# A change to a kernel

A Trainium2 kernel in raw Bass. Each change is traced through the code before it is run; then its result is given, and at the end why.

## The inputs

From the reference program:

~~~python
D_MODEL = 1024
BATCH = 1
SEQ = 256
DEPTH = 2
N_MIXERS = 2
N_HEADS = 16
HEAD_DIM = D_MODEL // N_HEADS
MOBA_BLOCK = 256
MOBA_TOPK = 3
Q_CHUNK = 32
ROPE_THETA = 10000.0
CONV_WIDTH = 3
D_FF = 2816
RMS_EPS = 1e-6
NEG_INF = -1e30
N_CONV_LAYERS = (DEPTH + 1) // 2
N_ATTN_LAYERS = DEPTH // 2
POOL_WINDOWS = (2, 4, 8, 16)
POOL_GROUP = D_MODEL // 8
POOL_WIDTH = POOL_GROUP * len(POOL_WINDOWS)
SSM_D_INNER = D_MODEL
SSM_HEAD_DIM = 64
SSM_HEADS = SSM_D_INNER // SSM_HEAD_DIM
SSM_GROUPS = 2
SSM_STATE = 128
SSM_CONV = 4
SSM_CHUNK = 128
SSM_CONV_DIM = SSM_D_INNER + 2 * SSM_GROUPS * SSM_STATE
EVEN_IN = POOL_WIDTH + SSM_D_INNER + SSM_CONV_DIM + SSM_HEADS
EVEN_MIX = POOL_WIDTH + SSM_D_INNER
FOX_HEADS = 8
FOX_HEAD_DIM = 64
FOX_WIDTH = FOX_HEADS * FOX_HEAD_DIM
MLA_HEADS = 8
MLA_NOPE = 64
MLA_ROPE = 32
MLA_V = 64
MLA_Q_RANK = 512
MLA_KV_RANK = 256
ODD_IN = 3 * FOX_WIDTH + FOX_HEADS + MLA_Q_RANK + MLA_KV_RANK + MLA_ROPE
ATTN_BLOCK = 128
LN_EPS = 1e-5
def setup_inputs(seed=0):
    out = dict(first_inputs(seed))
    for name, value in second_inputs(seed + 1).items():
        if name != "x":
            out[name + "_2"] = value
    return out
def setup_inputs(seed=0):
    import zlib
    import numpy as np
    out = dict(_drawn_inputs(seed))
    spreads = {}
    factors = {'ffn_norm': 3.149,
     'pool_scale_2': 3.271,
     'conv_b_2': 8.0,
     'q_norm_w_2': 8.0,
     'kv_norm_w_2': 8.0,
     'fgate_b_2': 36.136}
    for name, (base, spread) in spreads.items():
        noise = np.random.default_rng([zlib.crc32(name.encode()), seed]).standard_normal(out[name].shape)
        drawn = base * np.exp(spread * noise) if base else spread * noise
        out[name] = __import__('jax').numpy.asarray(drawn.astype(out[name].dtype))
    for name, factor in factors.items():
        out[name] = (out[name] * factor).astype(out[name].dtype)
    return out
~~~

## The kernel

This version passes the check below. Parts that the changes do not touch are left out, as marked.

~~~python
import itertools
from contextlib import ExitStack
import numpy as np
import concourse.bass as bass
from concourse import mybir
F32 = mybir.dt.float32
F32R = mybir.dt.float32r
ACT = mybir.ActivationFunctionType
ALU = mybir.AluOpType
AX_X = mybir.AxisListType.X
D, S, FF = 1024, 256, 2816
CW = 2048
# ... lines 13 to 16 left out
    def f(stage, name, layer, c0, n=256, pad=None):
# ... lines 18 to 37 left out
        for part in range(3):
# ... lines 39 to 65 left out
CHUNKS = {}
for _i, _p in enumerate(PLAN):
    CHUNKS.setdefault(_p[0], []).append(_i)
PER = {stage: PLAN[c[0]][6] for stage, c in CHUNKS.items()}
KTS = {stage: len(c) * PER[stage] for stage, c in CHUNKS.items()}
HEADED = ("ffn0", "ffn1", "ffn2", "ffn3")
LAST = {stage: 3 if stage == "down3" else 2 for stage in PER}
# ... lines 73 to 83 left out
CST = {}
# ... lines 85 to 89 left out
NCST = _n
# ... lines 91 to 113 left out
ALPHA = float((2 * 2) ** 0.25)
# ... lines 115 to 154 left out
def mixed_steps(text, f_stage, b):
    steps, stage = [], None
    for word in text.split():
# ... lines 158 to 161 left out
        elif word == "+":
            steps.append(("pump",))
        elif word in ("+h", "+l"):
            steps.append(({"+h": "pump_hi", "+l": "pump_lo"}[word],))
        elif word == "head":
            steps += head_steps(stage, b - 1)
        elif word == "headturn":
            steps.append(("headturn", stage, 1))
        elif word == "end":
            steps += [s for s in end_steps(stage, b) if s not in steps]
        elif name == "t":
            steps.append(("t", stage) + numbers)
        elif name in ("e", "g"):
            steps.append(("part", stage, 0, "eg".index(name)) + numbers)
        elif name == "f":
            steps.append(("f", f_stage) + numbers)
        else:
            steps.append((name,) + numbers)
    return steps
def end_steps(stage, b):
    kts = range(KTS[stage] - LAST[stage] * PER[stage], KTS[stage])
    out = []
    if 5 <= b < 8:
        for t, j in ((0, 0), (0, 1), (1, 0)):
            out += [("part", stage, t, j, kt) for kt in kts] + [("add", b, t, j)]
            if (t, j) == (0, 1):
                out += [("mean", b, 0), ("centre", b, 0, 0), ("centre", b, 0, 1), ("stats", b, 0)]
# ... lines 189 to 219 stand in the diff
    out += [("pump",), ("pump",)] + [("lsq", 0, 0)] * (h == "cq")
    out += [("t", stage, kt, 1) for kt in range(4)] + [("pump",)]
    if h in HEADED:
        out.append(("headturn", h, 0))
    out += [("t", stage, kt, 1) for kt in range(4, 8)]
    if h in HEADED:
        out.append(("evict", h, 1))
    elif h == "z0":
        out += [("dtin", 1), ("zsilu", 0, 1)]
    return out + [("pump_lo",)]
def ffn_steps(q, b):
# ... lines 231 to 244 left out
    for kt in range(22 - 2 * LAST[f"down{q}"]):
        out += [("t", f"down{q}", kt, 0), ("t", f"down{q}", kt, 1)] + [("pump",)] * (kt % 2)
    return out + end_steps(f"down{q}", b)
def all_steps():
    out = [("warmup", WARM_START), ("turn0", 0, 0), ("turn0", 0, 1), ("full", 0, 0), ("turn0", 1, 0),
           ("turn0", 1, 1), ("full", 1, 0), ("first", 0), ("full", 0, 1), ("full", 1, 1), ("square", 0), ("square", 1),
           ("first", 1), ("turned0", 0, 1), ("turned0", 1, 1), ("whi", 0), ("rest", 0, 0, 1), ("rest", 0, 1, 1), ("wlo", 0),
# ... lines 252 to 261 left out
    for kt in range(4):
# ... lines 263 to 271 left out
    return out
STEPS = all_steps()
def counted(kind):
    return {s: n + 1 for n, s in enumerate(x for x in STEPS if x[0] == kind)}
def releases(s):
    if s[0] == "t":
        _, stage, kt, t = s
        return kt % PER[stage] == PER[stage] - 1 and t == 1 or stage in ("uq", "ukv") and t == 0 and kt == KTS[stage] - 1
    if s[0] == "lo":
        return s[2] == 7
# ... lines 282 to 287 stand in the diff
F_AT = {(s[1], s[2]): n + 1 for n, s in enumerate(
    x for x in STEPS if x[0] == "f" and x[3] == (0 if PLAN[f_chunk(x[1], x[2])][5] == 128 else 1))}
EVEN_RING = [s[0] + ".".join(map(str, s[1:] or (0,))) for s in STEPS if s[0] in (
    "mix", "ends", "btok", "cb", "xtok", "decay", "state", "ysum", "yoff", "yt")]
HEAD_AT = {stage: 2 * n + 2 for n, stage in enumerate(s[1] for s in STEPS if s[0] == "headturn" and s[2])}
ROPE_AT, CROSS_AT, ACROSS_AT = counted("rope"), counted("cross"), counted("across")
VALUED = [s[1] for s in STEPS if s[0] == "p"]
def valued_from(last):
    n = VALUED.index(last)
    return VALUED[n - 1] + 1 if n else 0
def valued_at(head):
    return 1 + sum(last < head for last in VALUED)
def t_end(stage):
    return T_AT["t", stage, KTS[stage] - 1, 1]
END_STAGE = {1: "sc_out", 2: "down0", 3: "moba_out", 4: "down1", 5: "even_out", 6: "down2", 7: "odd_out", 8: "down3"}
class Seq:
    def __init__(self, eng, sem):
        self.eng, self.sem, self.n, self.past = eng, sem, 0, {}
    def wait_ge(self, sem, value):
        if self.past.get(sem.name, 0) < value:
            self.past[sem.name] = value
            self.eng.wait_ge(sem, value)
    def own(self, instruction):
        instruction.then_inc(self.sem, 1)
        self.n += 1
    def settle(self):
        self.wait_ge(self.sem, self.n)
class Area:
    def __init__(self, nc, at, limit, names):
        self.nc, self.at, self.limit, self.names = nc, at, limit, names
    def take(self, shape, dt=F32):
# ... lines 319 to 321 left out
        t = self.nc.alloc_sbuf_tensor_at(f"t{next(self.names)}", shape, dt, offset=self.at)
        self.at += (n + 31) // 32 * 32
        assert self.at <= self.limit, (self.at, self.limit)
# ... lines 325 to 328 left out
def program(nc, ctx, wts, vec, cst, rows, small, pw, x_in, out):
# ... lines 330 to 332 left out
    area_at = lambda at: Area(nc, at, limit, names)
# ... lines 334 to 337 left out
    X = fixed.take([128, 2, D])
    XN = fixed.take([128, 2, D])
    xt_at = fixed.at
    XT = fixed.take([128, 8, 2, S], F32R)
    XTh, XTl = XT[:, :, 0, :], XT[:, :, 1, :]
    grow_at = fixed.at
    grow = fixed.take([128, 1024])
    brow_at = fixed.at
# ... lines 346 to 349 left out
    st = fixed.take([128, 64])
    mhalf = fixed.take([128, 2])
    mix_base = (fixed.at + ALIGN - 1) // ALIGN * ALIGN
    ps = ctx.enter_context(nc.psum_tensor("ps", [128, 8, 512], F32))
# ... lines 354 to 363 left out
    def half_of(j):
        return slice(j * 512, (j + 1) * 512)
    def tok(t):
        return slice(t * 128, (t + 1) * 128)
# ... lines 368 to 371 left out
    cS, cv = (area.take([128, 2, 512]) for _ in range(2))
    rr, diag, ones = area.take([128, S]), area.take([128, 2, 128]), area.take([128, 128])
    cy_at = area.at
    cy, prod = (area.take([128, 2, 512]) for _ in range(2))
# ... lines 376 to 378 left out
    yg, yu, sg = (area.take([128, 2, 512]) for _ in range(3))
# ... lines 380 to 382 left out
    rot_tmp = [rot.take([128, 8, 32]) for _ in range(2)]
# ... lines 384 to 386 left out
    zS = XN
    xb = area.take([128, 12, S])
    Ph = area.take([128, 4, S], F32R)
    us = area_at(area.at).take([128, 4, S + 1])
    Pl = area.take([128, 4, S], F32R)
    area.at += 32
    xtok, xdt = (area.take([128, 2, D]) for _ in range(2))
# ... lines 394 to 437 left out
    s_f, s_t = sem("s_f_chunk_done"), sem("s_t_chunk_done")
# ... lines 439 to 487 left out
        stage, form = PLAN[i][0], PLAN[i][1]
# ... lines 489 to 491 left out
        kt = (c + 1) * PER[stage] - 1
        if stage in ENDED and kt >= KTS[stage] - LAST[stage] * PER[stage]:
# ... lines 494 to 511 left out
    def ffn_read(q, n):
        if n > 1:
            return wide_at(q, n)
        if q < 2:
            return s_cv, 22 * q + n + 1
        return (s_pr if n % 2 else s_silu), 11 * q + n // 2 + 1
# ... lines 518 to 555 left out
    def t_bank(stage, t, j):
        if stage in ("z1", "z2"):
            return 3 * t if stage == "z1" else 1 + t
        return T_BANK[stage] + t if stage in T_BANK else 2 * t + j
# ... lines 560 to 562 left out
        if stage in T_BANK or stage in ("z1", "z2"):
# ... lines 564 to 573 left out
        if stage in ("q0", "k0"):
# ... lines 575 to 595 left out
        kt = (valued_from(16 * a + last) - 16 * a) // 2
# ... lines 597 to 601 left out
        kt = kt if a == 0 else kt % 4
# ... lines 603 to 611 left out
        if stage in ("moba_out", "odd_out"):
# ... lines 613 to 625 left out
        if stage in ("moba_out", "odd_out"):
# ... lines 627 to 629 left out
        if stage in ("uq", "ukv"):
# ... lines 631 to 652 left out
        kind = was.rstrip("0123456789.")
# ... lines 654 to 676 left out
    ATT_MEM = (moba_mem, odd_mem)
# ... lines 678 to 680 left out
    def qk_of(a, h, is_q, cols):
        if a == 0:
            return (qT if is_q else kT)[64 * (h % 2):64 * (h % 2) + 64, h // 2, cols]
        if h < 8:
            return (qh if is_q else kh)[:, h, cols]
        return (qmT if is_q else kmT)[:, h - 8, cols]
    def att_scale(a, h):
        return float(96) ** -0.5 if a == 1 and h >= 8 else 0.125
    def acc(t, j):
        return ps[:, 2 * t + j, :]
# ... lines 691 to 700 left out
    def rows_of(t, j):
        return X[:, t, half_of(j)]
    def pe_program():
        mm, turn = nc.tensor.matmul, nc.tensor.transpose
        def f_block(stage, n, blk):
# ... lines 706 to 709 left out
            o, c = ps[:, bank, blk * S:(blk + 1) * S], slice(blk * 128, (blk + 1) * 128)
# ... lines 711 to 713 left out
            if stage in WIDE:
# ... lines 715 to 717 left out
                cols = [slice(0, 128), slice(128, 256)]
                for m in blocks:
                    for kt in order[:7]:
                        pe.wait_ge(*x_ready(b, kt))
                        mm(ps[:, bank + m, :], H[:, kt, cols[m]], XT[:, kt, :, :].rearrange("p c s -> p (c s)"),
# ... lines 723 to 725 left out
                for m in blocks:
                    for kt in order:
                        mm(ps[:, bank + m, 0:S], L[:, kt, cols[m]], XTh[:, kt, :], start=False, stop=False)
                for m in blocks:
                    ins = mm(ps[:, bank + m, :], H[:, last, cols[m]], XT[:, last, :, :].rearrange("p c s -> p (c s)"),
# ... lines 731 to 734 left out
            for k0 in (0, 4):
                if k0 == 4:
                    pe.wait_ge(s_lo, split_at(i))
                for kt in range(k0, k0 + 4):
                    pe.wait_ge(s_xh, xh_at(b, 1, kt // 4))
                    mm(o, H[:, kt, c], XTh[:, kt, :], start=kt == 0, stop=False)
                    mm(o, L[:, kt, c], XTh[:, kt, :], start=False, stop=False)
                for kt in range(k0, k0 + 4):
                    pe.wait_ge(*x_ready(b, kt))
                    ins = mm(o, H[:, kt, c], XTl[:, kt, :], start=False, stop=kt == 7)
            if blk == width // 128 - 1:
                ins.then_inc(s_f, 1)
        def first_half(quarter):
# ... lines 748 to 750 left out
            for blk in range(2):
                for kt in (2 * quarter, 2 * quarter + 1):
                    ins = mm(ps[:, blk, 0:S], W[:, kt, blk * 128:(blk + 1) * 128], XF[:, kt, :], start=kt == 0, stop=False)
            ins.then_inc(s_rawread, 1)
        def second_half():
            H = wh[:, 0, :].rearrange("p (k n) -> p k n", k=8)
            L = wl[:, 0, :].rearrange("p (k n) -> p k n", k=8)
            for w, x in ((H, XTh), (H, XTl), (L, XTh)):
                pe.wait_ge(*((s_hi, 1) if w is H else (s_lo, 1)))
                pe.wait_ge(*((s_xh, xh_at(0, 1, 1)) if x is XTh else (s_xl, xl_at(0, 1, 1))))
                for blk in range(2):
                    for kt in range(4, 8):
# ... lines 763 to 769 stand in the diff
            H = wh[:, i % NHI, 0:n * per].rearrange("p (k n) -> p k n", k=per)
            L = wl[:, i % NLO, 0:n * per].rearrange("p (k n) -> p k n", k=per)
            hi, lo = t_in(stage, kt, False)[:, tok(t)], t_in(stage, kt, True)[:, tok(t)]
            pe.wait_ge(s_lo, split_at(i))
            one_tile = stage[:4] == "head" or stage in ("q0", "z0", "cq")
            if one_tile:
                pe.wait_ge(s_xh, xh_at(t_norm(stage), t, kt // 4))
            else:
                pe.wait_ge(*t_ready(stage, kt))
            for part in passes:
                a, w = ((hi, H), (hi, L), (lo, H))[part]
                if one_tile and part == 2:
                    pe.wait_ge(s_xl, xl_at(t_norm(stage), t, kt // 4))
                for j in js:
# ... lines 784 to 791 stand in the diff
            bank, src = 4 + 2 * t + j, (X if b >= 4 or b == 0 else XN)[:, t, half_of(j)]
            if b > 0:
                pe.wait_ge(*turn_bank_free(b, bank))
                pe.wait_ge(s_norm, normed_at(b, t, j))
            else:
                pe.wait_ge(s_id, 16)
                pe.wait_ge(s_x[t], 16)
            for i in range(4):
                ins = turn(ps[:, bank, tok(i)], src[:, tok(i)], ident)
            ins.then_inc(s_turn, 1)
        def head_turned(stage, t):
            pe.wait_ge(*head_copied(stage, t))
            for i in range(4):
                if i % 2 == 0:
                    pe.wait_ge(*acc_free(f_ready(stage), 1, i // 2))
                ins = turn(head_bank(t, i), head_rows(t)[:, tok(i)], ident)
            ins.then_inc(s_headt, 1)
        def scores(a, h):
# ... lines 810 to 821 left out
            for t, c0, c1 in ((0, 0, 128), (1, 128, 384)):
                for i in heads:
                    ins = mm(ps[:, 4 + i % 2, c0:c1], qk_of(a, i, True, tok(t)), qk_of(a, i, False, slice(0, c1 - c0)),
# ... lines 825 to 827 left out
        def turn_probs(s, a, h):
# ... lines 829 to 831 left out
            for c in range(3):
                ins = turn(ps[:, 6, tok(c)], Pb[:, h % 4, tok(c)], ident)
            ins.then_inc(s_pt, 1)
        def values(a, last):
            PT, first = ATT_MEM[a][1], valued_from(16 * a + last) - 16 * a
            if first:
                pe.wait_ge(s_ol, valued_at(16 * a + first - 1))
# ... lines 839 to 845 left out
            for n, h in enumerate(range(first, last, 2)):
                for kt, q, p in ((0, slice(0, 256), slice(0, 256)), (1, slice(128, 256), slice(256, 384))):
                    for i in (h, h + 1):
                        ins = mm(ps[64 * (i % 2):64 * (i % 2) + 64, 7, n * S + q.start:n * S + q.stop],
                                 value_of(a, i, kt), PT[:, i % 4, p], start=kt == 0, stop=kt == 1)
            ins.then_inc(s_pv, 1)
        def cross(s, half, is_q, i0):
            pe.wait_ge(*six_free(s))
            pe.wait_ge(s_rope, max(ROPE_AT["rope", half, is_q, t] for t in range(2)))
            for i in range(2):
                for t in range(2):
                    c0 = 512 * (1 - is_q) + (2 * i0 + i) * 128
                    ins = turn(ps[:, 6, i * S + t * 128:i * S + (t + 1) * 128], XN[:, t, c0:c0 + 128], ident)
            ins.then_inc(s_cross, 1)
        def even_step(name, *k):
# ... lines 861 to 863 left out
            if name == "mix":
# ... lines 865 to 867 left out
                mm(ps[:, bank, 0:S], pwt[:, g, :], summed(2 * (g % 2) + (g + 1) % 2), start=True,
                   stop=True).then_inc(s_mix, 1)
            elif name == "ends":
                pe.wait_ge(s_dready, 1)
                mm(ps[:, bank, 0:16], GT, da[:, 0:16], start=True, stop=True)
                mm(ps[:, bank, 16:32], U, da[:, 16:32], start=True, stop=True).then_inc(s_endm, 1)
            elif name == "btok":
                pe.wait_ge(s_xs, 1)
                for g in range(2):
                    ins = turn(ps[:, bank, tok(g)], xb[:, 8 + g, 0:128], ident)
                ins.then_inc(s_btm, 1)
            elif name == "cb":
                pe.wait_ge(s_xs, 2)
                for i in range(4):
                    c, g = i // 2, i % 2
                    ins = mm(ps[:, bank, tok(i)], xb[:, 8 + g, tok(c)], xb[:, 10 + g, tok(c)], start=True, stop=True)
                ins.then_inc(s_cbm, 1)
            elif name == "xtok":
                g, t = k
                pe.wait_ge(s_xs, XBC.index(2 * g + 1) + 1)
                for i in range(4):
                    ins = turn(ps[:, bank, tok(i)], xb[:, 4 * g + i, tok(t)], ident)
                ins.then_inc(s_xtm, 1)
            elif name == "decay":
                n = k[0]
                pe.wait_ge(s_after, 1)
                for part, spread in enumerate((s_spread, s_spread_lo)):
                    pe.wait_ge(spread, n + 1)
                    ins = mm(ps[:, bank, :], GTr[:], uda[:, part].rearrange("p i l -> p (i l)"),
                             start=part == 0, stop=part == 1)
                ins.then_inc(s_decm, 1)
            elif name == "state":
# ... lines 900 to 902 left out
                mm(ps[:, bank, :], Btok[:, tok(g)], xdec[:, half_of(g)], start=True, stop=True).then_inc(s_stm, 1)
            elif name == "ysum":
# ... lines 905 to 908 left out
                for i in range(4):
                    h = 8 * g + 4 * q + i
                    ins = mm(ps[:, bank, i * 64:(i + 1) * 64], ex[:, n % 2, i, :], xdt[:, c, h * 64:(h + 1) * 64],
                             start=True, stop=True)
                ins.then_inc(s_ym, 1)
            elif name == "yoff":
# ... lines 915 to 917 left out
                mm(ps[:, bank, 0:256], xb[:, 10 + g, 128:256], prev[:, h0 * 64:(h0 + 4) * 64], start=True,
                   stop=True).then_inc(s_yom, 1)
            elif name == "yt":
                pe.wait_ge(s_gn, 2)
                for i in range(2):
                    for t in range(2):
                        ins = turn(ps[:, bank, i * S + t * 128:i * S + (t + 1) * 128],
                                   xtok[:, t, tok(2 * k[0] + i)], ident)
                ins.then_inc(s_ytm, 1)
        def latent(k):
# ... lines 928 to 930 left out
            for i in range(2):
                for t in range(2):
                    ins = turn(ps[:, bank, i * S + t * 128:i * S + (t + 1) * 128],
                               cqkv[k // 2][t][:, tok(2 * (k % 2) + i)], ident)
            ins.then_inc(s_latm, 1)
        def forget_sums():
            pe.wait_ge(s_lf, 1)
            pe.wait_ge(s_xl, xl_at(6, 1, 0))
            mm(ps[0:8, 6, 0:S], lf[:, 0:8], UO, start=True, stop=False)
            mm(ps[0:8, 6, 128:S], lf[:, 8:16], U, start=False, stop=True).then_inc(s_fcm, 1)
        def across(s, a, i):
# ... lines 942 to 948 left out
            for h in range(2):
                for t in range(2):
                    src = qm[t] if a == 0 else km[:, t, :]
                    ins = turn(ps[0:96, 6, h * S + t * 128:h * S + (t + 1) * 128],
                               src[:, (2 * i + h) * 96:(2 * i + h + 1) * 96], ident)
            ins.then_inc(s_acm, 1)
        for s in STEPS:
# ... lines 956 to 958 left out
                    second_half()
                else:
                    f_block(*k)
            elif kind == "t":
                t_part(s, *k, js=range(len(t_cols(k[0]))))
            elif kind == "hi":
                t_part(s, *k, js=[0], passes=(0, 1))
            elif kind == "lo":
                t_part(s, *k, js=[0], passes=(2,))
            elif kind == "headturn":
# ... lines 969 to 974 stand in the diff
                turn_rows(0, *k)
            elif kind == "first":
                first_half(*k)
            elif kind == "scale":
                t = k[0]
                pe.wait_ge(s_full, 4)
                pe.wait_ge(s_diag, t + 1)
                turn(ps[:, 7, tok(t)], diag[:, t, :], ident).then_inc(s_rrm, 1)
            elif kind == "warmup":
                pe.wait_ge(s_zeros, 1)
                for _ in range(k[0]):
                    mm(ps[:, 0, 0:256], Mh[:, 0, 0:128], Mh[:, 0, :], start=True, stop=True)
# ... lines 987 to 1002 left out
    def act_program():
        copy, activation = nc.scalar.copy, nc.scalar.activation
        nxt = [NHI]
        def hi(i):
# ... lines 1007 to 1013 left out
        def first_hi():
            sl = slice(CW // 2, CW)
            act.wait_ge(s_raw[0], 16)
            copy(wh[:, 0, sl], wraw[:, 0, sl]).then_inc(s_hi, 1)
        def squared(b, t, j):
            act.wait_ge(s_add, 4 * (b - 1) + 2 * t + j + 1)
            activation(acc(t, j), rows_of(t, j), ACT.Square,
                       accum_out=st[:, 4 * t + j:4 * t + j + 1]).then_inc(s_sq, 1)
        def deviations(b, t):
# ... lines 1023 to 1025 left out
            activation(ps[:, 4 + 2 * t:6 + 2 * t, :], XN[:, t, :].rearrange("p (a n) -> p a n", a=2), ACT.Square,
                       bias=st[:, 16 * t + 14:16 * t + 15], scale=1.0 / 32,
                       accum_out=st[:, 16 * t + 13:16 * t + 14]).then_inc(s_dev, 1)
        def first_tap(dst, src, name, col, done, bias=None):
            for blk in range(2):
                sl = slice(blk * S, (blk + 1) * S)
                if bias is None:
# ... lines 1033 to 1068 left out
        def exps(a, h):
            H, (Pb, _, sc), k = 16 * a + h, ATT_MEM[a], h % 4
# ... lines 1071 to 1091 left out
        def copy_values(stage, v, c0, done):
            act.wait_ge(s_t, t_end(stage))
            for t in range(2):
                copy(v[:, t, c0:c0 + 512], ps[:, t_bank(stage, t, 0), :]).then_inc(done, 1)
# ... lines 1096 to 1104 left out
        def even_step(name, *k):
# ... lines 1106 to 1120 left out
            elif name == "dtsoft":
                e, u, _, _, l = dt_soft
# ... lines 1123 to 1168 left out
            elif name == "zsilu":
                half, t = k
                c0, n = ((0, 496), (496, 264), (760, 264))[half]
                act.wait_ge(s_t, T_AT["lo", "z0", 7, 0] if half == t == 0 else t_end(f"z{half}"))
                if half == 0:
                    act.wait_ge(s_dtadd, t + 1)
                activation(zS[:, t, c0:c0 + n], ps[:, t_bank(f"z{half}", t, 0), 0:n], ACT.Silu).then_inc(s_zs, 1)
            elif name == "gate":
                for t in range(2):
                    act.wait_ge(s_gate, t + 1)
                    activation(xdt[:, t, :], xtok[:, t, :], ACT.Square, accum_out=st[:, t:t + 1]).then_inc(s_gsq, 1)
# ... lines 1180 to 1182 left out
        def odd_step(name, *k):
            if name == "lsq":
                x, t = k
                n, c = (512, 256)[x], 40 + 2 * x + t
                act.wait_ge(s_t, T_AT["lo", "cq", 7, 0] if (x, t) == (0, 0) else t_end(("cq", "ckv")[x]))
                if x:
                    act.wait_ge(s_fin, 2)
                activation(cqkv[x][t], ps[:, 2 - 2 * x + t, 0:n], ACT.Square,
                           accum_out=st[:, c:c + 1]).then_inc(s_lsq, 1)
# ... lines 1192 to 1196 left out
            elif name == "fsoft":
                e, u, _, _, l = f_soft
                softplus(1, e, u, l)
            elif name == "queries":
                t = k[0]
                act.wait_ge(s_latm, 3)
                act.wait_ge(s_t, T_AT["t", "uq", 3, t])
# ... lines 1204 to 1206 left out
            elif name == "kvs":
# ... lines 1208 to 1210 left out
                act.wait_ge(s_t, T_AT["t", "ukv", 1, t])
# ... lines 1212 to 1232 left out
        for s in STEPS:
# ... lines 1234 to 1242 left out
            elif kind == "square":
                t = k[0]
                act.wait_ge(s_x[t], 16)
                for j in range(2):
                    activation((cv if t else cS)[:, j, :], X[:, t, half_of(j)], ACT.Square,
                               accum_out=st[:, 4 * t + j:4 * t + j + 1]).then_inc(s_sq, 1)
            elif kind == "warmup":
                if k[0] == WARM_START:
                    first = slice(CST["ident"], NCST)
                    nc.scalar.dma_start(cs[:, first], cst[:, first]).then_inc(s_id, 16)
# ... lines 1253 to 1256 left out
            elif kind == "add":
# ... lines 1258 to 1261 left out
            elif kind == "diag":
# ... lines 1263 to 1265 left out
                activation(diag[:, t, :], ones[:], ACT.Copy, scale=st[:, 60 + t:61 + t]).then_inc(s_diag, 1)
# ... lines 1267 to 1270 left out
            elif kind == "turn":
# ... lines 1272 to 1274 left out
            elif kind == "evict":
                stage, t = k
                act.wait_ge(s_t, T_AT[("lo", f"head_{stage}", 7, 0) if t == 0 else ("t", f"head_{stage}", 7, 1)])
# ... lines 1278 to 1326 left out
    def dve_program():
        tt, ts, stt = nc.vector.tensor_tensor, nc.vector.tensor_scalar, nc.vector.scalar_tensor_tensor
        nxt = [NLO]
        def lo(i):
# ... lines 1331 to 1337 left out
        def first_lo():
            sl = slice(CW // 2, CW)
            dve.wait_ge(s_hi, 1)
            tt(wl[:, 0, sl], wraw[:, 0, sl], wh[:, 0, sl].bitcast(F32), ALU.subtract).then_inc(s_lo, 1)
        def sc_wide_sum(n, dst):
# ... lines 1343 to 1345 left out
            tt(d, ps[:, bank:bank + 2, 0:S], d, ALU.add).then_inc(s_sc_wide, 1)
        def added(b, t, j):
            xs, c = rows_of(t, j), st[:, 4 * t + j:4 * t + j + 1]
            stage = END_STAGE[b]
            dve.wait_ge(s_t, T_AT["part", stage, t, j, KTS[stage] - 1])
            if b >= 5:
                o = st[:, 16 * t + 6 * j:16 * t + 6 * j + 6]
                rs = XN[:, t, half_of(j)]
                if b < 8:
                    stt(out=rs, in0=xs, scalar=ALPHA, in1=acc(t, j), op0=ALU.mult, op1=ALU.add,
                        accum_out=st[:, 16 * t + j:16 * t + j + 1]).then_inc(s_add, 1)
# ... lines 1357 to 1363 stand in the diff
            else:
                tt(xs, acc(t, j), xs, ALU.add).then_inc(s_add, 1)
# ... lines 1366 to 1371 stand in the diff
                dve.wait_ge(s_sq, 4 * b + 2 * t + 2)
                dve.settle()
                stt(out=c[1], in0=c[1], scalar=1.0 / D, in1=c[0], op0=ALU.mult, op1=ALU.add).then_inc(s_stats, 1)
                return
            if b < 8:
                dve.wait_ge(s_dev, 2 * b + t - 9)
# ... lines 1378 to 1384 stand in the diff
        def mean(b, t):
            c = [st[:, 16 * t + i:16 * t + i + 1] for i in (0, 1, 12, 14)]
            dve.wait_ge(s_add, 4 * (b - 1) + 2 * t + 2)
            ts(c[3], c[0], c[1], -1.0 / (32 * D), ALU.add, ALU.mult).then_inc(s_mean, 1)
            dve.own(ts(c[2], c[0], c[1], 1.0 / D, ALU.add, ALU.mult))
        def normed(b, t, j):
            sl = half_of(j)
            xs, rs = X[:, t, sl], XN[:, t, sl]
            dve.wait_ge(s_row, row_at(b))
            if b < 5:
                dve.wait_ge(s_pow, 2 * b + t + 1)
                stt(out=xs if b == 4 else rs, in0=xs, scalar=st[:, 4 * t + 1:4 * t + 2], in1=grow[:, sl],
                    op0=ALU.mult, op1=ALU.mult).then_inc(s_norm, 1)
                return
            sq = st[:, 16 * t + 13:16 * t + 14]
            dve.settle()
            dve.wait_ge(s_pow, 2 * b + t + 1)
            stt(out=xs, in0=xs, scalar=sq, in1=brow[:, sl], op0=ALU.mult, op1=ALU.add).then_inc(s_norm, 1)
        def centred(b, t, j):
            sl = half_of(j)
            dve.wait_ge(s_row, row_at(b))
            dve.settle()
            dve.own(stt(out=X[:, t, sl], in0=XN[:, t, sl], scalar=st[:, 16 * t + 12:16 * t + 13], in1=grow[:, sl],
                        op0=ALU.subtract, op1=ALU.mult))
        def other_taps(dst, src, name, col, stride, taps, tapped, done):
            for n in range(1, taps):
                for blk in range(2):
# ... lines 1412 to 1415 left out
                    ins = stt(out=o, in0=src[:, blk * S:(blk + 1) * S - n],
                              scalar=vcol(name, col + blk + (taps - 1 - n) * stride), in1=o, op0=ALU.mult, op1=ALU.add)
                    if done and (n, blk) == (taps - 1, 1):
                        ins.then_inc(done, 1)
                    else:
                        dve.own(ins)
        def split(parts, hi_sem, hi_at, done):
            dve.wait_ge(hi_sem, hi_at)
            for src, hi, lo_, scale in parts:
                if scale is None:
                    ins = tt(lo_, src, hi.bitcast(F32), ALU.subtract)
                else:
                    ins = stt(out=lo_, in0=src, scalar=scale, in1=hi.bitcast(F32), op0=ALU.mult, op1=ALU.subtract)
# ... lines 1429 to 1445 left out
        def wide_sum(q, n):
# ... lines 1447 to 1449 left out
            if q < 2:
                u = conv_in(q, n).rearrange("p (a s) -> p a s", a=2)
                dve.wait_ge(s_half_out, 20 * q + n - 1)
                tt(u, ps[:, bank:bank + 2, 0:S], u, ALU.add).then_inc(s_wide, 1)
# ... lines 1454 to 1458 left out
        def maxima(a, h):
            H, (Pb, _, sc), k, bank = 16 * a + h, ATT_MEM[a], h % 4, 4 + h % 2
# ... lines 1461 to 1464 left out
            for sl, masked, col in ((slice(0, 128), MASK[:, 128:256], 0), (slice(128, 384), MASK, 1)):
                ins = nc.vector.tensor_tensor_reduce(
                    out=Pb[:, k, sl], in0=ps[:, bank, sl], in1=masked, scale=-att_scale(a, h), scalar=3.0e38,
                    op0=ALU.add, op1=ALU.min, accum_out=sc[:, k, col:col + 1])
            ins.then_inc(s_nmax, 1)
        def normalise(a, h):
            H, (Pb, _, sc), k = 16 * a + h, ATT_MEM[a], h % 4
            dve.wait_ge(s_exp, H + 1)
            dve.own(nc.vector.reciprocal(sc[:, k, 6:8], sc[:, k, 4:6]))
            dve.settle()
            ts(Pb[:, k, 0:128], Pb[:, k, 0:128], sc[:, k, 6:7], None, ALU.mult)
            ts(Pb[:, k, 128:384], Pb[:, k, 128:384], sc[:, k, 7:8], None, ALU.mult).then_inc(s_pnorm, 1)
        def rope_half(src, dst, heads, half, tab, t, tmp, done):
# ... lines 1478 to 1485 left out
            dve.own(tt(o2, x2, cos, ALU.mult))
            dve.settle()
            tt(o1, o1, t1, ALU.subtract)
            ins = tt(o2, o2, t2, ALU.add)
# ... lines 1490 to 1493 left out
        def softplus(call, x, bufs):
# ... lines 1495 to 1499 left out
            ts(u[:], e[:], 1.0, None, ALU.add).then_inc(s_soft_v, 1)
# ... lines 1501 to 1514 left out
        def rms(t, dst, src, n, col, squared_, stats_, powed, done, at):
            c = st[:, col:col + 1]
            dve.wait_ge(squared_, at)
            ts(c, c, 1.0 / n, RMS_EPS, ALU.mult, ALU.add).then_inc(stats_, 1)
            dve.wait_ge(powed, at)
            ts(dst, src, c, None, ALU.mult).then_inc(done, 1)
        def even_step(name, *k):
# ... lines 1522 to 1529 left out
            elif name == "dtin":
                t = k[0]
                dve.wait_ge(s_t, t_end("z0") if t else T_AT["lo", "z0", 7, 0])
                tt(da[:, 16 * t:16 * t + 16], ps[:, t_bank("z0", t, 0), 496:512], sm[:, 0:16], ALU.add).then_inc(s_dtadd, 1)
# ... lines 1534 to 1582 left out
            elif name == "ysum":
                n = k[0]
                g, c, q = n // 4, n // 2 % 2, n % 2
                sl = slice((8 * g + 4 * q) * 64, (8 * g + 4 * q + 4) * 64)
                dve.wait_ge(s_ym, n + 1)
                dve.wait_ge(s_xd, 2 * g + c + 1)
                tt(xtok[:, c, sl], ps[:, bank, 0:256], xtok[:, c, sl], ALU.add).then_inc(s_ysum, 1)
            elif name == "yoff":
                n = k[0]
                h0, i = 8 * (n // 4) + 4 * (n % 2), YOFF.index(n) + 1
                sl = slice(h0 * 64, (h0 + 4) * 64)
# ... lines 1594 to 1601 left out
                tt(xtok[:, 1, sl], xtok[:, 1, sl], yo[:, i % 2, :], ALU.add).then_inc(s_yadd, 1)
# ... lines 1603 to 1613 left out
        def odd_step(name, *k):
            if name == "lrms":
# ... lines 1616 to 1618 left out
                ts(cqkv[x][t], ps[:, 2 - 2 * x + t, 0:(512, 256)[x]], st[:, c:c + 1], None, ALU.mult).then_inc(s_lrms, 1)
            elif name == "latent":
                h_, l_, wname = ((CQh, CQl, "q_norm_w_2"), (CKh, CKl, "kv_norm_w_2"))[k[0] // 2]
                kts = (2 * (k[0] % 2), 2 * (k[0] % 2) + 1)
                split([(ps[:, (7, 4, 5)[k[0]], i * S:(i + 1) * S], h_[:, kt, :], l_[:, kt, :], vcol(wname, kt))
                       for i, kt in enumerate(kts)], s_lath, k[0] + 1, s_lat)
            elif name == "forget":
                dve.wait_ge(s_t, t_end("ckv"))
                tt(lf[:].rearrange("p (t c) -> p t c", t=2), ps[:, 0:2, 288:296],
                   sm[:, 48:56].unsqueeze(1).to_broadcast([128, 2, 8]), ALU.add).then_inc(s_fin, 1)
                nc.vector.tensor_copy(krt, ps[:, 0:2, 256:288]).then_inc(s_fin, 1)
            elif name == "fsoft":
                dve.wait_ge(s_fin, 1)
                softplus(1, lf[:], f_soft)
                dve.own(ts(lf[:], lf[:], 0.0, None, ALU.min))
                dve.settle()
# ... lines 1635 to 1639 left out
            elif name == "queries":
# ... lines 1641 to 1643 left out
                dve.settle()
# ... lines 1645 to 1649 left out
            elif name == "krope":
# ... lines 1651 to 1653 left out
                for t in range(2):
                    rope_half(krt[:, t:t + 1, :], kr2[:, t:t + 1, :], 1, 16, ROPE2, t, odd_tmp, None)
                    dve.settle()
# ... lines 1657 to 1661 left out
        for s in STEPS:
            kind, k = s[0], s[1:]
            if kind in ("pump", "pump_lo"):
                lo(nxt[0])
                nxt[0] += 1
            elif kind == "wlo":
                if k[0] == 0:
                    first_lo()
                else:
                    lo(k[0])
            elif kind == "square":
                t = k[0]
                c = [st[:, 4 * t + i:4 * t + i + 1] for i in range(2)]
                dve.wait_ge(s_sq, 2 * t + 2)
                dve.own(ts(c[0], c[0], 1.0 / D, RMS_EPS, ALU.mult, ALU.add))
                dve.settle()
                stt(out=c[1], in0=c[1], scalar=1.0 / D, in1=c[0], op0=ALU.mult, op1=ALU.add).then_inc(s_stats, 1)
            elif kind == "vectors":
                dve.wait_ge(s_vec, 16)
            elif kind == "mask":
                dve.wait_ge(s_in, 32)
            elif kind == "add":
# ... lines 1684 to 1689 stand in the diff
                normed(*k)
            elif kind == "centre":
                centred(*k)
            elif kind == "rest":
                b, t, j = k
                dve.wait_ge(s_xh, xh_at(b, t, j))
                x = XF[:, 4 * j:4 * j + 4, tok(t)] if b == 0 else turned(t, j)
                tt(xt_of(XTl, t, j), x, xt_of(XTh, t, j).bitcast(F32), ALU.subtract).then_inc(s_xl, 1)
            elif kind == "scale":
                if k[0] == 1:
                    dve.wait_ge(s_rrm, 2)
                    dve.own(nc.vector.tensor_copy(rr[:], ps[:, 7, 0:S]))
                    dve.settle()
# ... lines 1703 to 1730 left out
            elif kind == "sc_b":
                m = k[0]
                sc_wide_sum(3 * m + 2, prod)
                dve.settle()
# ... lines 1735 to 1746 left out
            elif kind == "rope":
                half, is_q, t = k
                dve.wait_ge(s_t, t_end(("k", "q")[is_q] + str(half)))
# ... lines 1750 to 1753 left out
                c0 = 512 * (1 - is_q)
                rope_half(ps[:, t_bank(("k", "q")[is_q] + str(half), t, 0), :].rearrange("p (h d) -> p h d", d=64),
                          XN[:, t, c0:c0 + 512].rearrange("p (h d) -> p h d", d=64), 8, 32, ROPE, t, rot_tmp, s_rope)
# ... lines 1757 to 1769 left out
    def pool_program():
        tt, copy, memset = nc.gpsimd.tensor_tensor, nc.gpsimd.tensor_copy, nc.gpsimd.memset
# ... lines 1772 to 1778 left out
        def pool_sums(g):
            at = 2 * (g % 2)
# ... lines 1781 to 1785 left out
            pool.own(tt(summed(at), us[:, g, 1:S + 1], us[:, g, 0:S], ALU.add))
            for i in range(1, g + 1):
                pool.settle()
                pool.own(tt(summed(at + i % 2), summed(at + (i + 1) % 2), summed(at + (i + 1) % 2, 1 << i), ALU.add))
            cnt = cs[:, CST["cnt"] + 16 * g:CST["cnt"] + 16 * g + 16]
            src, dst = (summed(at + (g + n) % 2) for n in range(2))
            pool.settle()
            pool.own(tt(dst[:, 0:16], src[:, 0:16], cnt, ALU.mult))
            pool.settle()
# ... lines 1795 to 1802 left out
        for s in STEPS:
            kind, k = s[0], s[1:]
            if kind == "rows":
# ... lines 1806 to 1813 left out
                elif b == 7:
                    pool.wait_ge(s_t, T_AT["t", "odd_out", 3, 1])
                load_rows(b)
            elif kind == "square":
                pool.wait_ge(s_stats, k[0] + 1)
                pool.wait_ge(s_half, 1)
                tt(st[:, 60 + k[0]:61 + k[0]], st[:, 4 * k[0] + 1:4 * k[0] + 2], mhalf[:, 0:1], ALU.pow).then_inc(s_pow, 1)
# ... lines 1821 to 1856 left out
    def sp_program():
# ... lines 1858 to 1869 left out
        dma(X[:, 0, :], x_in[0, tok(0), :]).then_inc(s_x[0], 16)
        dma(X[:, 1, :], x_in[0, tok(1), :]).then_inc(s_x[1], 16)
        for c0, c1, done in ((0, 512, s_first[0]), (512, 1024, s_first[1]), (1024, CW, s_raw[0])):
            dma(wraw[:, 0, c0:c1], wts[0, :, c0:c1]).then_inc(done, 16)
# ... lines 1874 to 1879 left out
        for s in STEPS:
# ... lines 1881 to 1896 left out
            elif kind == "norm" and k[0] == 8:
                _, t, j = k
                sp.wait_ge(s_norm, normed_at(8, t, j))
                dma(out[0, tok(t), half_of(j)], X[:, t, half_of(j)]).then_inc(s_out, 16)
# ... lines 1901 to 1906 left out
def layout(i):
    wts = np.zeros((len(PLAN), 128, CW), np.float32)
    for n, (_, _, name, layer, cols, width, nk, k0) in enumerate(PLAN):
        names = name if isinstance(name, tuple) else (name,)
        dst = wts[n, :, 0:width * nk].reshape(128, nk, width)
        at = 0
        for part, (c0, m) in enumerate(cols):
# ... lines 1914 to 1941 left out
~~~

## The check

Each version is built for the chip and then run in the instruction-level simulator with its race detector on. The run must end, and the outputs must be finite and agree with the reference within bounds. A version can fail by a data race, a semaphore race, a deadlock, NaN or inf, wrong values, a read of memory that it has not written, or a refusal by the build. The simulator fills memory that was never written with NaN and refuses most reads of bytes that still belong to an earlier tile.

## Change 1, to the kernel above

~~~diff
--- before.py
+++ after.py
@@ -189,31 +189,31 @@
         out += [("norm", b, 0, 0), ("norm", b, 0, 1)]
         for n, kt in enumerate(kts):
             out.append(("part", stage, 1, 1, kt))
-            if n in (2, 3):
-                out.append(("turn", b, 0, n - 2))
+            if n == 3:
+                out += [("turn", b, 0, 0), ("turn", b, 0, 1)]
         return out + [("add", b, 1, 1), ("mean", b, 1), ("centre", b, 1, 0), ("centre", b, 1, 1), ("stats", b, 1),
                       ("rest", b, 0, 0), ("rest", b, 0, 1), ("norm", b, 1, 0), ("norm", b, 1, 1)]
     for t, j in ((0, 0), (0, 1), (1, 0)):
         out += [("part", stage, t, j, kt) for kt in kts] + [("add", b, t, j)]
         if (t, j) == (0, 1):
             out += [("stats", b, 0)] + normed_steps(b, 0, 0) + normed_steps(b, 0, 1)
+    if b == 8:
+        for piece in range(2):
+            out += [("piece", stage, kt, piece) for kt in kts] + [("add_piece", piece)]
+        return out + [("stats", 8, 1)] + [(kind, 8, 1, j) for kind in ("centre", "norm") for j in range(2)]
     for n, kt in enumerate(kts):
         out.append(("part", stage, 1, 1, kt))
-        if b < 8 and n in (1, 2):
-            out.append(("turn", b, 0, n - 1))
+        if b < 8 and n == 2:
+            out += [("turn", b, 0, 0), ("turn", b, 0, 1)]
     out.append(("add", b, 1, 1))
-    if b == 8:
-        return out + [("stats", b, 1)] + [(kind, b, 1, j) for kind in ("centre", "norm") for j in range(2)]
     return out + [("rest", b, 0, 0), ("stats", b, 1), ("rest", b, 0, 1), ("norm", b, 1, 0), ("norm", b, 1, 1)]
 def normed_steps(b, t, j):
     return [("centre", b, t, j)] * (b >= 5) + [("norm", b, t, j)]
 def head_steps(h, b):
     stage = f"head_{h}" if h in HEADED else h
     lo = [("lo", stage, kt, 0) for kt in range(8)]
-    n = 4 if b >= 5 else 0
-    out = [("hi", stage, kt, 0) for kt in range(8)] + lo[:n] + [("turn", b, 1, 0)]
-    n, m = n, (8 if b >= 5 else 2)
-    out += lo[n:m] + [("turn", b, 1, 1)] + lo[m:]
+    n = 6 if b >= 5 else 2
+    out = [("hi", stage, kt, 0) for kt in range(8)] + lo[:n] + [("turn", b, 1, 0), ("turn", b, 1, 1)] + lo[n:]
     if h in HEADED:
         out.append(("evict", h, 0))
     out += [("rest", b, 1, 0), ("rest", b, 1, 1)] + [("dtin", 0), ("zsilu", 0, 0)] * (h == "z0")
@@ -282,6 +282,9 @@
     if s[0] == "part":
         _, stage, t, j, kt = s
         return kt == KTS[stage] - 1 or ((t, j) == (1, 1) and kt % PER[stage] == PER[stage] - 1)
+    if s[0] == "piece":
+        _, stage, kt, piece = s
+        return kt == KTS[stage] - 1
     return False
 T_AT = {s: n + 1 for n, s in enumerate(x for x in STEPS if releases(x))}
 ENDED = {s[1] for s in STEPS if s[0] == "part"}
@@ -763,7 +766,7 @@
                         ins = mm(ps[:, blk, 0:S], w[:, kt, blk * 128:(blk + 1) * 128], x[:, kt, :], start=False,
                                  stop=w is L and kt == 7)
             ins.then_inc(s_f, 1)
-        def t_part(step, stage, kt, t, js, passes=(0, 1, 2)):
+        def t_part(step, stage, kt, t, js, passes=(0, 1, 2), piece=None):
             per = PER[stage]
             i, k, cols = CHUNKS[stage][kt // per], kt % per, t_cols(stage)
             n = PLAN[i][5]
@@ -784,8 +787,12 @@
                     if kt == 0 and part == 0:
                         pe.wait_ge(*t_bank_free(stage, t, j))
                     c0, c1 = cols[j]
-                    ins = mm(ps[:, t_bank(stage, t, j), 0:c1 - c0], a, w[:, k, c0:c1],
-                             start=kt == 0 and part == 0, stop=kt == KTS[stage] - 1 and part == 2)
+                    at = 0
+                    if piece is not None:
+                        at = 256 * piece
+                        c0, c1 = c0 + at, c0 + at + 256
+                    ins = mm(ps[:, t_bank(stage, t, j), at:at + c1 - c0], a, w[:, k, c0:c1],
+                             start=kt == 0 and part == 0, stop=kt == KTS[stage] - 1 and part == 2 and piece != 0)
             if releases(step):
                 ins.then_inc(s_t, 1)
         def turn_rows(b, t, j):
@@ -969,6 +976,8 @@
                 head_turned(*k)
             elif kind == "part":
                 t_part(s, k[0], k[3], k[1], [k[2]])
+            elif kind == "piece":
+                t_part(s, k[0], k[1], 1, [1], piece=k[2])
             elif kind == "turn":
                 turn_rows(*k)
             elif kind == "turn0":
@@ -1357,7 +1366,11 @@
                     return
                 stt(out=rs, in0=xs, scalar=ALPHA, in1=acc(t, j), op0=ALU.mult, op1=ALU.add).then_inc(s_add, 1)
                 dve.wait_ge(s_add, 4 * (b - 1) + 2 * t + j + 1)
-                dve.own(nc.vector.bn_stats(out=o, in_=rs))
+                if t == 0:
+                    dve.own(nc.vector.bn_stats(out=o, in_=rs))
+                else:
+                    for i in range(2):
+                        dve.own(nc.vector.bn_stats(out=st[:, 32 + 6 * i:38 + 6 * i], in_=rs[:, 256 * i:256 * i + 256]))
                 return
             if b == 1:
                 stt(out=xs, in0=acc(t, j), scalar=st[:, 60 + t:61 + t], in1=xs, op0=ALU.mult, op1=ALU.add).then_inc(s_add, 1)
@@ -1366,6 +1379,13 @@
             if j == 0:
                 dve.wait_ge(s_sq, 4 * b + 2 * t + 1)
                 dve.own(ts(c, c, 1.0 / D, RMS_EPS, ALU.mult, ALU.add))
+        def added_piece(i):
+            cols = slice(512 + 256 * i, 768 + 256 * i)
+            dve.wait_ge(s_t, T_AT["piece", "down3", KTS["down3"] - 1, i])
+            dve.own(stt(out=XN[:, 1, cols], in0=X[:, 1, cols], scalar=ALPHA, in1=ps[:, 3, 256 * i:256 * i + 256],
+                        op0=ALU.mult, op1=ALU.add))
+            dve.settle()
+            dve.own(nc.vector.bn_stats(out=st[:, 44 + 6 * i:50 + 6 * i], in_=XN[:, 1, cols]))
         def stats(b, t):
             if b < 5:
                 c = [st[:, 4 * t + i:4 * t + i + 1] for i in range(2)]
@@ -1378,7 +1398,7 @@
                 ts(st[:, 16 * t + 13:16 * t + 14], st[:, 16 * t + 13:16 * t + 14], LN_EPS, None, ALU.add).then_inc(s_stats, 1)
                 return
             dve.settle()
-            dve.own(nc.vector.bn_aggr(out=st[:, 16 * t + 12:16 * t + 14], in_=st[:, 16 * t:16 * t + 12]))
+            dve.own(nc.vector.bn_aggr(out=st[:, 16 * t + 12:16 * t + 14], in_=st[:, 32:56] if t else st[:, 0:12]))
             dve.settle()
             sq = st[:, 16 * t + 13:16 * t + 14]
             ts(sq, sq, LN_EPS, None, ALU.add).then_inc(s_stats, 1)
@@ -1684,6 +1704,8 @@
                 added(*k)
             elif kind == "mean":
                 mean(*k)
+            elif kind == "add_piece":
+                added_piece(*k)
             elif kind == "stats":
                 stats(*k)
             elif kind == "norm":
~~~

### Trace

1. Hunks in order.
- `end_steps`, 5 <= b < 8: both `("turn", b, 0, j)` steps now come at n == 3. PE order, banks 4 and 5, `s_norm`, `s_turn`.
- `end_steps`, b == 8: the `("part", down3, 1, 1, kt)` steps become `piece` steps for piece 0 and 1, each followed by `add_piece`; `("add", 8, 1, 1)` goes. Bank 3, `s_t`, `s_add`.
- `end_steps`, b < 5: both turns at n == 2.
- `head_steps`: both `("turn", b, 1, j)` steps after `lo[:6]` (b >= 5) or `lo[:2]`. Banks 6 and 7.
- `releases`: a `piece` step counts at the last kt; `T_AT` changes.
- `t_part`: `piece` selects 256 weight columns and 256 columns of the bank; `stop` is off for piece 0.
- PE dispatch for `piece`, with t = 1, j = 1.
- `added`: for b == 8, t == 1, two `bn_stats` into `st[:, 32:38]` and `st[:, 38:44]`.
- `added_piece`: reads bank 3, writes `XN[:, 1, 512:1024]` and `st[:, 44:56]`.
- `stats`: `bn_aggr` for t == 1 reads `st[:, 32:56]`.
- DVE dispatch for `add_piece`.

2. The range `kts` for down3. `ffn_steps` has `range(22 - 2 * LAST[...])`, which matches `KTS - LAST * PER` with KTS = 22 and PER = 2. `LAST["down3"]` is 3, so `kts = range(16, 22)`. Steps `("t", "down3", kt, 1)` for kt 0 to 15 have already accumulated into `ps[:, 3, 0:512]`, where `t_bank` gives `2 * t + j` = 3, the index that `added_piece` uses.

3. Accumulation in the pieces. Piece 0 writes `ps[:, 3, 0:256]` with `w[:, k, c0:c0+256]` for kt 16 to 21, three passes each. Piece 1 writes `ps[:, 3, 256:512]` with the next 256 columns. `start=kt == 0 and part == 0` is false throughout, since kt >= 16. The bits were set over all 512 columns at kt 0, so each piece adds to its own half. `stop` is true only at kt 21, part 2, piece 1. Each column receives all 22 kt terms once, and the sums are right.

4. Moved turns. At b = 5, `kts` has four entries (LAST 2, PER 2 for the down stages), so n reaches 3 and n == 2 exists as well. PER of the other end stages is in omitted lines, but the old code already used n == 3 and n == 2. The order of turns among themselves is still (0,0), (0,1), (1,0), (1,1), so `s_turn` counts keep their meaning. Does a later turn close a cycle? `turn_rows` waits on `s_norm` at `normed_at(b, t, j)`, and `("norm", b, 0, j)` stands earlier in the list and depends only on earlier parts. In `head_steps`, `("norm", b, 1, j)` ended the previous `end_steps`. `("rest", b, 1, j)` still follows both turns in the list. The `lo` steps wait on `xl_at(..., 0, kt // 4)`, raised by `("rest", b, 0, j)`, which precede them. `turn_bank_free` is omitted. Every printed wait of these steps points backwards in the step list, so no cycle forms through them.

5. `s_t` counts. Let `T_AT["part", "down3", 1, 0, 21]` be N. The old steps released at kt 17, 19 and 21 of (1,1); the new ones release at `("piece", down3, 21, 0)` = N+1 and `("piece", down3, 21, 1)` = N+2. `t_part` increments under the same `releases(step)`, so the table and the increments agree. The chunk-release function near `if stage in ENDED and kt >= KTS[stage] - LAST[stage] * PER[stage]` may look up a removed `("part", down3, 1, 1, kt)` key; its body and callers are omitted. Down3 is the last stage in `END_STAGE`, so the printed lines show no later chunk that would ask.

6. Bank 3 between PE and DVE. `added_piece(0)` does `dve.wait_ge(s_t, T_AT["piece", "down3", KTS["down3"] - 1, i])`, which passes at N+1, and then reads `ps[:, 3, 0:256]` on all 128 partitions. PE goes from `("piece", down3, 21, 0)` straight to `("piece", down3, 16, 1)`. `add_piece` has no branch in the printed PE dispatch. What does PE wait on there? `pe.wait_ge(s_lo, split_at(i))` and `pe.wait_ge(*t_ready(stage, kt))` take the same i and kt as in piece 0, and `Seq.past` drops them as already met. `t_bank_free` is waited only `if kt == 0 and part == 0`, which never holds for kt 16 to 21. The DVE read increments only the DVE's own semaphore through `dve.own`, and no printed PE line waits on it. So 18 matmuls write `ps[:, 3, 256:512]` with nothing ordering them against the DVE read of `ps[:, 3, 0:256]`. The Trainium skill, "PSUM — Partial Sum Buffer", states that a TensorE write and a VectorE read in one bank and quadrant collide even on disjoint columns, and that PSUM is to be guarded by bank and quadrant, not by address. The increment at N+1 releases the read just as piece 1 starts, and both cover all four quadrants. This is an unordered PSUM bank conflict. The same read also falls before the group's `stop`; that page allows a synchronised read in mid-group, so the open group alone is no fault on the chip.

7. `added_piece` on SBUF. It reads `X[:, 1, 512:768]` and then `768:1024`, the same bytes that the removed `added(8, 1, 1)` read. It writes the same half of `XN`. `dve.settle()` stands between the `stt` and the `bn_stats` that reads its output. The `stt` has one PSUM input, which is legal. The removed add took away one `s_add` increment, value 4·7+2+1+1 = 32. Its own wait went with it; `mean` does not run for b = 8, and `squared` belongs to the b < 5 path by its `s_sq` counts, with the dispatch omitted.

8. The `st` columns. `added(8, 1, 0)` writes 32:38 and 38:44 after waiting on `s_add` = 31. The pieces write 44:50 and 50:56. `bn_aggr` reads 32:56, four groups of 256 elements each, after `dve.settle()`, so every column is freshly written, and its output at 28:30 is disjoint. Columns 40 to 43 were used by `lsq` on ACT and `lrms` on DVE in the odd layer. Those feed `latent`, attention and `odd_out`, which come before down3 through `s_lrms` and later waits, and the DVE write waits on down3's `s_t`. 56 is below the 64 columns and below `st[:, 60 + t]`.

9. Tail. `("stats", 8, 1)`, `centre` and `norm` keep their order; `centred` settles before reading `XN` and `st[:, 28]`. The output DMA waits on `normed_at(8, t, j)`, unchanged.

10. Weighing. The moved turns, the counts and the statistics close on printed lines, and nothing printed points to a refusal by the build. The conflict of step 6 has no ordering on any schedule, and it is met near the end of the run, at `added_piece(0)` against piece 1. A pass needs the detector to track PSUM by address only; the bytes are disjoint, so that stays possible. The forecast is a data race in the form of a bank conflict on bank 3.

Verdict before the run: it fails with a data race (chance of passing: 22 in 100).

### Result

The version failed with a data race.

~~~text
PsumBankConflict: PSUM bank conflict (core 0): DVE READ(ps) and the earlier PE WRITE(ps) both use PSUM bank 3, partitions 0-31, and nothing orders them: the earlier instruction is PE instruction #6431 and engine DVE is only synchronized with PE instructions through #6425.
Prior Instruction I-7388 :  PE Matmult out=[dt.float32@ps_set+1792:[[4096, 128], [1, 256]]] in=[dt.float32r@t1_50_set+7936:[[10240, 128], [1, 256]], dt.float32r@t24_73_set+4480:[[5632, 128], [1, 128]]] start_tensor_calc=False stop_tensor_calc=False tile_size=(128, 128) tile_position=(0, 0) 
Current Instruction I-11346 : DVE TensorScalarPtr wait:S[s_t_chunk_done]>=128 out=[dt.float32@t4_53_set+1536:[[2048, 128], [1, 256]]] in=[dt.float32@t3_52_set+1536:[[2048, 128], [1, 256]], 1.4142135623730951, dt.float32@ps_set+1536:[[4096, 128], [1, 256]]] op0=AluOpType.mult reverse0=False op1=AluOpType.add reverse1=False apply_transpose=False is_tensor_scalar_addr=False is_scalar_tensor_tensor=True is_tensor_tensor_scan=False negate_second_output=False  update:S[s_dve_own]++1
~~~

## Trying a fix

Step 6 already found this fault. The DVE instruction, after its `s_t` wait for 128 (piece 0's release), reads `ps` +1536, bank 3 columns 0:256; PE #6431 writes +1792, piece 1's columns 256:512. DVE knows PE only through #6425. Piece 1's tail needs its own bank.

~~~diff
--- before.py
+++ after.py
@@ -788,10 +788,13 @@
                         pe.wait_ge(*t_bank_free(stage, t, j))
                     c0, c1 = cols[j]
-                    at = 0
+                    bank, fresh = t_bank(stage, t, j), kt == 0
                     if piece is not None:
-                        at = 256 * piece
-                        c0, c1 = c0 + at, c0 + at + 256
-                    ins = mm(ps[:, t_bank(stage, t, j), at:at + c1 - c0], a, w[:, k, c0:c1],
-                             start=kt == 0 and part == 0, stop=kt == KTS[stage] - 1 and part == 2 and piece != 0)
+                        c0, c1 = c0 + 256 * piece, c0 + 256 * piece + 256
+                    if piece == 1:
+                        bank, fresh = t_bank(stage, 0, 0), kt == KTS[stage] - LAST[stage] * PER[stage]
+                        if fresh and part == 0:
+                            pe.wait_ge(s_add, 4 * (8 - 1) + 1)
+                    ins = mm(ps[:, bank, 0:c1 - c0], a, w[:, k, c0:c1],
+                             start=fresh and part == 0, stop=kt == KTS[stage] - 1 and part == 2)
             if releases(step):
                 ins.then_inc(s_t, 1)
@@ -1381,8 +1384,10 @@
                 dve.own(ts(c, c, 1.0 / D, RMS_EPS, ALU.mult, ALU.add))
         def added_piece(i):
-            cols = slice(512 + 256 * i, 768 + 256 * i)
+            cols, rows_n = slice(512 + 256 * i, 768 + 256 * i), XN[:, 1, half_of(1)]
             dve.wait_ge(s_t, T_AT["piece", "down3", KTS["down3"] - 1, i])
-            dve.own(stt(out=XN[:, 1, cols], in0=X[:, 1, cols], scalar=ALPHA, in1=ps[:, 3, 256 * i:256 * i + 256],
-                        op0=ALU.mult, op1=ALU.add))
+            if i == 0:
+                dve.own(stt(out=rows_n, in0=rows_of(1, 1), scalar=ALPHA, in1=acc(1, 1), op0=ALU.mult, op1=ALU.add))
+            else:
+                dve.own(tt(XN[:, 1, cols], ps[:, 0, 0:256], XN[:, 1, cols], ALU.add))
             dve.settle()
             dve.own(nc.vector.bn_stats(out=st[:, 44 + 6 * i:50 + 6 * i], in_=XN[:, 1, cols]))
~~~

Piece 1 now opens a group in bank 0 after `s_add` reaches 29, when the DVE has read `acc(0, 0)`. Bank 3 has no PE write after `s_t` 128, so the DVE reads all of it, then adds bank 0 to the last 256 columns after piece 1. Each product is still counted once. The risks are columns 256:512 of bank 3, which get no `stop`, though `forget_sums` leaves columns likewise, and a left-out user of bank 0. Chance of passing: 88 in 100.

The patched version passed the check.

The pass confirms that no unordered bank access remains, that the unstopped columns of bank 3 are accepted, and that the sums agree within bounds; the patched version was not run on a chip. The patch cures the fault and keeps the overlap of piece 1 with piece 0's add. It gives up the single-bank sum: piece 0's add covers 512 columns, and the last 256 are added to a second time. That no left-out line uses bank 0 there was a guess, against which the check reported nothing.

## Why change 1 failed

The deciding rule comes from the Trainium skill, "PSUM — Partial Sum Buffer": two engines in one bank and quadrant at once collide, even on disjoint columns. Before the change, `added` waited for down3's last matmul into bank 3 before it read that bank, and no PE write to it followed. By that page, a chip would be harmed where the accesses overlap: status 1004 and mostly wrong data read (not run).

The trace in hindsight. The forecast was right. Step 6 decided it, with the right cause, bank and columns.

Step 4 attaches a reason to the wrong boundary: "At b = 5, `kts` has four entries (LAST 2, PER 2 for the down stages)". `END_STAGE[5]` is `even_out`, whose PER is not printed; the down stage is b = 6.

Steps 4, 5 and 7 rested on left-out lines (`turn_bank_free`, the chunk-release lookup, the `squared` dispatch), so step 10 claims too much where it says that the moved turns and the counts "close on printed lines". The failing run settles that the build accepted the removed keys, that nothing deadlocked before `added_piece(0)`, and that the detector tracks PSUM by bank. The single-bank sums of step 3 were never compared with the reference. The patched version keeps the moved turns and the `st` columns, and its pass bears both out.

To carry over. When an accumulation is split into column pieces so that an early piece can be evacuated sooner, check whether the later piece's matmuls write the same PSUM bank and quadrant as that read. Disjoint columns do not separate them; another bank, another quadrant or an ordering between the read and the matmuls, such as a PE wait on the read, does.
